# A change to a kernel

A Trainium2 kernel in Tile. Each change is traced through the code before it is run; then its result is given, and at the end why.

## The inputs

From the reference program:

~~~python
D_MODEL = 1024
BATCH = 1
SEQ = 256
DEPTH = 1
DEC_BATCH = 1
DEC_SEQ = 2048
PAST_LEN = 128
D_MIX = D_MODEL
HEAD_DIM = 64
N_Q_HEADS = (D_MIX // 2) // HEAD_DIM
N_KV_HEADS = 2
Q_PER_KV = N_Q_HEADS // N_KV_HEADS
D_ATTN = N_Q_HEADS * HEAD_DIM
D_KV = N_KV_HEADS * HEAD_DIM
D_LRU = D_MIX - D_ATTN
N_LRU_BLOCKS = 8
LRU_BLOCK = D_LRU // N_LRU_BLOCKS
LRU_C = 8.0
CONV_W = 4
CONV_PAD = (2, 1)
D_IN = D_ATTN + 2 * D_KV + 2 * D_LRU
D_FF = 4 * D_MODEL
GRID_W = 64
ROPE_HALF = HEAD_DIM // 2
ROPE_THETA = 10000.0
Q_BLOCK = 128
EPS = 1e-6
kernel_name = "hymba_rglru_axial_gqa_encoder"
_drawn_inputs = setup_inputs
def setup_inputs(seed: int = 0) -> dict:
    key = jax.random.key(seed)
    ks = jax.random.split(key, 20)
    f32 = jnp.float32
    def nrm(k, shape, scale):
        return jax.random.normal(k, shape, f32) * scale
    a0 = jax.random.uniform(ks[12], (DEPTH, 2, D_LRU), f32, minval=0.9, maxval=0.999)
    return {
        "x_prompt": nrm(ks[0], (BATCH, SEQ, D_MODEL), 1.0),
        "x_sample": nrm(ks[1], (DEC_BATCH, DEC_SEQ, D_MODEL), 1.0),
        "norm_mix_g": 1.0 + nrm(ks[2], (DEPTH, D_MODEL), 0.02),
        "w_in": nrm(ks[3], (DEPTH, D_MODEL, D_IN), D_MODEL ** -0.5),
        "q_norm_g": 1.0 + nrm(ks[4], (DEPTH, HEAD_DIM), 0.02),
        "k_norm_g": 1.0 + nrm(ks[5], (DEPTH, HEAD_DIM), 0.02),
        "conv_w": nrm(ks[6], (DEPTH, CONV_W, D_LRU), CONV_W ** -0.5),
        "conv_b": nrm(ks[7], (DEPTH, D_LRU), 0.01),
        "lru_wa": nrm(ks[8], (DEPTH, 2, N_LRU_BLOCKS, LRU_BLOCK, LRU_BLOCK), LRU_BLOCK ** -0.5),
        "lru_ba": nrm(ks[9], (DEPTH, 2, D_LRU), 0.01),
        "lru_wx": nrm(ks[10], (DEPTH, 2, N_LRU_BLOCKS, LRU_BLOCK, LRU_BLOCK), LRU_BLOCK ** -0.5),
        "lru_bx": nrm(ks[11], (DEPTH, 2, D_LRU), 0.01),
        "lru_lambda": jnp.log(a0) - jnp.log1p(-a0),
        "w_out": nrm(ks[13], (DEPTH, D_MIX, D_MODEL), D_MIX ** -0.5),
        "norm_mlp_g": 1.0 + nrm(ks[14], (DEPTH, D_MODEL), 0.02),
        "w_up": nrm(ks[15], (DEPTH, D_MODEL, D_FF), D_MODEL ** -0.5),
        "w_down": nrm(ks[16], (DEPTH, D_FF, D_MODEL), D_FF ** -0.5),
        "norm_final_g": 1.0 + nrm(ks[17], (D_MODEL,), 0.02),
    }
def setup_inputs(seed=0):
    import zlib
    import numpy as np
    out = dict(_drawn_inputs(seed))
    spreads = {}
    factors = {'norm_mix_g': 4.647,
     'q_norm_g': 8.0,
     'k_norm_g': 8.0,
     'lru_ba': 36.691,
     'lru_bx': 33.948,
     'norm_mlp_g': 10.885,
     'norm_final_g': 8.213,
     'conv_b': 6.241}
    for name, (base, spread) in spreads.items():
        noise = np.random.default_rng([zlib.crc32(name.encode()), seed]).standard_normal(out[name].shape)
        drawn = base * np.exp(spread * noise) if base else spread * noise
        out[name] = __import__('jax').numpy.asarray(drawn.astype(out[name].dtype))
    for name, factor in factors.items():
        out[name] = (out[name] * factor).astype(out[name].dtype)
    return out
~~~

## The kernel

This version passes the check below. Parts that the changes do not touch are left out, as marked.

~~~python
import itertools
import math
from contextlib import ExitStack
import numpy as np
import concourse.bass as bass
import concourse.tile as tile
from concourse import mybir
from concourse._compat import with_exitstack
from concourse.masks import make_identity
F32 = mybir.dt.float32
FR = mybir.dt.float32r
AF = mybir.ActivationFunctionType
ALU = mybir.AluOpType
AX = mybir.AxisListType
PSUM = bass.MemoryType.PSUM
P = 128
D = 1024
KC = D // P
SEQ = 256
DEC = 2048
T = SEQ + DEC
NT = 512
EPS = 1e-6
# ... lines 24 to 39 stand in the diff
V_QG, V_QGS, V_KG, V_KGS = 24, 25, 26, 27
V_CW, V_CB = 28, 44
V_BA, V_BX, V_LAM = 48, 56, 64
NV = 72
def f32(ap):
    return ap.bitcast(F32)
class Ticks:
    def __init__(self):
        self.active = []
    def spawn(self, g):
        self.active.append(g)
        return g
    def tick(self):
        for g in list(self.active):
            if next(g, self) is self:
                self.active.remove(g)
# ... lines 56 to 59 left out
def trunk(ctx, tc, xT, w_in, w_out, w_up, w_down, vecs, wa, wx, cos, sin, outT):
    nc = tc.nc
    mm = nc.tensor.matmul
    act = nc.scalar.activation
    tt = nc.vector.tensor_tensor
    stt = nc.vector.scalar_tensor_tensor
    ts = nc.vector.tensor_scalar
    gtt = nc.gpsimd.tensor_tensor
    scan = nc.vector.tensor_tensor_scan
    load = nc.sync.dma_start
    store = nc.sync.dma_start
    def loadr(out, src):
        load(f32(out), src)
    ticks = Ticks()
    tick, spawn = ticks.tick, ticks.spawn
    const = ctx.enter_context(tc.tile_pool(name="const", bufs=1))
    dram = ctx.enter_context(tc.tile_pool(name="dram", bufs=1, space=bass.MemoryType.DRAM))
    def dtile(shape, name):
        return dram.tile(shape, F32, name=name, tag=name)
    def ctile(shape, name, dt=F32):
        return const.tile(shape, dt, name=name, tag=name)
    vec = ctile([P, NV], "vec")
    load(vec, vecs)
    def vcol(i):
        return vec[:, i:i + 1]
    eps = ctile([P, 1], "eps")
# ... lines 86 to 88 left out
    ones_d = ctile([P, P], "ones_d")
    nc.vector.memset(ones_d, 1.0 / D)
    segs = [("p", 0, SEQ)] + [(f"s{i}", SEQ + NT * i, NT) for i in range(4)]
    k_d = {r: dtile([2, P, n], f"k_d{r}") for r, n in (("p", SEQ), ("s", DEC))}
    v_d = {r: dtile([P, n // P, 2, P], f"v_d{r}") for r, n in (("p", SEQ), ("s", DEC))}
    q_d = {r: dtile([4, 2, P, n], f"q_d{r}") for r, _, n in segs}
    a_d = {r: dtile([4, 2, P, n], f"a_d{r}") for r, _, n in segs}
    r_d = {r: dtile([4, 2, P, n], f"r_d{r}") for r, n in (("p", SEQ), ("s", DEC))}
    gel_d = {r: dtile([4, P, n], f"gel_d{r}") for r, n in (("p", SEQ), ("s", DEC))}
    sp_d = [[dtile([P, DEC], f"sp{i}_d{c}") for i in range(3)] for c in range(4)]
    x2_d = {r: dtile([8, P, n], f"x2_d{r}") for r, _, n in segs}
    class WStream:
# ... lines 101 to 109 left out
        def load(self, end):
            while self.at[0] < end:
                i = self.at[0]
                hi, _, first = self.saved[i]
                if first or hi is None:
                    self.f[i] = self._tile("wf", F32, i)
                    load(self.f[i], self.srcs[i])
                self.at[0] += 1
        def advance(self, now):
            self.load(min(now + self.ahead[0], len(self.srcs)))
            for st, a in list(enumerate(self.ahead))[1:]:
                while self.at[st] < min(now + a, len(self.srcs)):
                    i = self.at[st]
                    if i in self.kept:
                        tile_ = self.kept[i][st - 1]
                    else:
                        tile_ = self._tile(("wh", "wl")[st - 1], FR, i)
                    hi, lo, first = self.saved[i]
                    if st == 1:
                        self.h[i] = tile_
                        if i in self.f:
                            self.copy(i)(tile_, self.f[i])
                            if first and hi is not None:
                                store(hi, f32(tile_))
                        else:
                            loadr(tile_, hi)
                    else:
                        self.l[i] = tile_
                        f = self.f.pop(i, None)
                        if first:
                            self.sub(i)(tile_, f, f32(self.h[i]), op=ALU.subtract)
                            store(lo, f32(tile_))
                        else:
                            loadr(tile_, lo)
                    self.at[st] += 1
        def __getitem__(self, ik):
            i, k = ik
            s = slice(P * k, P * k + P)
            return self.h[i][:, s], self.l[i][:, s]
    def faster(g, every):
# ... lines 150 to 158 stand in the diff
        mm(ps, wh, xh, start=first, stop=False)
        mm(ps, wh, xl, start=False, stop=False)
        mm(ps, wl, xh, start=False, stop=last)
    def rsqrt_newton(ps, r, w, mul):
        act(r, ps, AF.Abs_reciprocal_sqrt, bias=eps)
# ... lines 164 to 172 stand in the diff
            keys += [("o", m + e, b) for b in range(2) for e in range(2)]
        keys += [(step, e) for step in up_down() for e in range(2)]
    srcs, saved, scratch = [], [], {}
    for key in keys:
        if key[0] == "i":
            w, e = w_in[key[1]], key[2]
        elif key[0] == "o":
# ... lines 180 to 183 left out
        srcs.append(halves(w)[e])
        first = key not in scratch
        if first:
            scratch[key] = [dtile([P, 512], f"w{t}_d{len(scratch)}") if t == "l" or key[0] == "i" else None
                            for t in ("h", "l")]
# ... lines 189 to 195 stand in the diff
    def mm_tile(name):
        return ps_m.tile([P, NT], F32, tag=next(banks[0]), name=name)
    half = []
    for i in range(2):
        o = ctile([P, P], f"ones_{i}", FR)
        nc.vector.memset(f32(o), 0.0)
        nc.vector.memset(f32(o[:, 64 * i:64 * i + 64]), 1.0)
        half.append(o)
# ... lines 204 to 206 left out
    def load_keys(r, k1, k2, o, n):
        for k, i in ((k1[0:64], 0), (k1[64:128], 1), (k2[0:64], 0)):
            loadr(k[:, :, o:o + n], k_d[r][i, :, o:o + n].rearrange("(a p) n -> p a n", a=2))
    def load_cat(r, t0, n, up):
        cat = []
        for i in range(4):
            c4 = up.tile([P, G, n], FR, tag=f"u{i % 2}", name=f"cat{i}")
            src = a_d[r][:, i] if i < 2 else r_d["p" if r == "p" else "s"][:, i - 2, :, t0:t0 + n]
            loadr(c4, src.rearrange("c p n -> p c n"))
            cat.append(c4)
        return cat
    with ExitStack() as c1:
        hp = c1.enter_context(tc.tile_pool(name="h1", bufs=2))
        cp = c1.enter_context(tc.tile_pool(name="c1", bufs=1))
        xs_ = right.enter_context(ExitStack())
        xp = xs_.enter_context(tc.tile_pool(name="x1", bufs=KC, side="right"))
        sb = c1.enter_context(tc.tile_pool(name="s1", bufs=1))
        sl = c1.enter_context(tc.tile_pool(name="sl1", bufs=2))
        lr = c1.enter_context(tc.tile_pool(name="lru", bufs=1))
        ps_a = c1.enter_context(tc.tile_pool(name="psa1", bufs=1, space=PSUM))
        ps_g = c1.enter_context(tc.tile_pool(name="psg1", bufs=3, space=PSUM))
        ones_h = cp.tile([P, P], F32, name="ones_h")
# ... lines 229 to 297 stand in the diff
        lam = vec[:, V_LAM:V_LAM + 8]
        lt = [ctile([P, 8], f"lt{i}") for i in range(5)]
        hrate = ctile([P, 8], "hrate")
        qrate = ctile([P, 8], "qrate")
        ts(lt[0], lam, -1.0, None, op0=ALU.mult)
        tt(lt[1], lt[0], lam, op=ALU.max)
        act(lt[1], lt[1], AF.Exp, scale=-1.0 / 16)
        for _ in range(4):
            tt(lt[1], lt[1], lt[1], op=ALU.mult)
        ts(lt[2], lt[1], 2.0, None, op0=ALU.add)
        nc.vector.reciprocal(lt[2], lt[2])
        tt(lt[1], lt[1], lt[2], op=ALU.mult)
        tt(lt[2], lt[1], lt[1], op=ALU.mult)
        ts(lt[3], lt[2], 1.0 / 17, 1.0 / 15, op0=ALU.mult, op1=ALU.add)
        for c in (13, 11, 9, 7, 5, 3, 1):
            tt(lt[3], lt[3], lt[2], op=ALU.mult)
            ts(lt[3], lt[3], 1.0 / c, None, op0=ALU.add)
        tt(lt[3], lt[3], lt[1], op=ALU.mult)
        ts(lt[4], lt[0], 0.0, None, op0=ALU.max)
        stt(out=lt[4], in0=lt[3], scalar=2.0, in1=lt[4], op0=ALU.mult, op1=ALU.add)
        ts(hrate, lt[4], -4.0, None, op0=ALU.mult)
        ts(qrate, lt[4], 2.0, None, op0=ALU.mult)
        hba = ctile([P, 16], "hba")
        ts(hba, vec[:, V_BA:V_BA + 16], 0.5, None, op0=ALU.mult)
        qkg = ctile([P, 4], "qkg")
# ... lines 323 to 329 stand in the diff
                for b in range(2):
                    store(wgf[64 * b:64 * b + 64, g, :, 64 * b:64 * b + 64],
                          src[:, 2 * c + b].rearrange("d i o -> i d o"))
            wgh = cp.tile([P, 2, 2, P], FR, tag="wgh", name="wgh", bufs=2)
# ... lines 334 to 378 stand in the diff
                load(sn[:, :pw], sin[:, p0:p0 + pw])
                q3, s3 = (t.rearrange("p (a m) -> p a m", m=pw) for t in (qq, sw[:, :w]))
                c3, n3 = (t[:, :pw].unsqueeze(1).to_broadcast([P, w // pw, pw]) for t in (ct, sn))
                stt(out=q3, in0=q3, scalar=g[:, 0:1], in1=c3, op0=ALU.mult, op1=ALU.mult)
# ... lines 383 to 407 stand in the diff
                nc.tensor.transpose(pt[:, i * P:(i + 1) * P], v[:, i * P:(i + 1) * P], ident)
            yield
            p4 = pt.rearrange("p (i f) -> p i f", f=P)
            for o in range(0, n // P, 2):
                vt = sl.tile([P, NT], FR, tag="xh", name="vt", bufs=2)
                vv = vt.rearrange("p (i k f) -> p i k f", i=2, k=2)
                for kv in range(2):
                    src = p4[:, o:o + 2, 64 * kv:64 * kv + 64]
                    hi = vv[:, :, kv, 64 - 64 * kv:128 - 64 * kv]
                    act(hi, src, AF.Copy)
                    tt(vv[:, :, kv, 64 * kv:64 * kv + 64], src, f32(hi), op=ALU.subtract)
                store(v_d[r][:, t0 // P + o:t0 // P + o + 2], f32(vv))
                yield
        def lru_gates(gates, xb, xc, gt, o, m, c):
            act(xc[:, o:o + m], xb[:, 0:m], AF.Identity, scale=vcol(V_CW + 4 * c), bias=vcol(V_CB + c))
            for j in range(1, 4):
                stt(out=xc[:, o:o + m], in0=xb[:, j:j + m], scalar=vcol(V_CW + 4 * c + j),
                    in1=xc[:, o:o + m], op0=ALU.mult, op1=ALU.add)
            xh = sl.tile([P, NT], FR, tag="xh", name="xh", bufs=2)
            act(xh[:, :m], xc[:, o:o + m], AF.Copy)
            xl = sl.tile([P, NT], FR, tag="xl", name="xl", bufs=2)
            gtt(xl[:, :m], xc[:, o:o + m], f32(xh[:, :m]), op=ALU.subtract)
            yield
            for d in range(2):
                for g in range(2):
                    ps = ps_g.tile([P, NT], F32, tag="g", name="ps_g")
                    mm3(ps[:, :m], gates[0][:, g, d, :], gates[1][:, g, d, :], xh[:, :m], xl[:, :m], True, True)
                    gi = 8 * g + 4 * d + c
# ... lines 436 to 442 stand in the diff
            s2 = lr.tile([P, 2, LW], F32, tag="s2", name="s2")
            sf, sb_ = s2[:, 0, :], s2[:, 1, :]
            left = {}
            for (xb, o, m, c) in pieces:
                if c not in gate_w:
                    while any(g in ticks.active for g in left.get(c - 2, ())):
                        yield
                    gate_w[c] = load_gates(c)
                g = lru_gates(gate_w[c], xb, xc, [[af, ab], [vf, vb]], o, m, c)
                next(g)
                convs[gen] -= 1
                left.setdefault(c, []).append(spawn(g))
                yield
            while any(g in ticks.active for l in left.values() for g in l):
                yield
            for (a, s, v, d) in ((af, sf, vf, 0), (ab, sb_, vb, 1)):
                for (o, m, c, _) in groups:
                    q = slice(4 * d + c, 4 * d + c + 1)
                    act(s[:, o:o + m], a[:, o:o + m], AF.Tanh, scale=qrate[:, q], bias=qrate[:, q])
                    act(a[:, o:o + m], a[:, o:o + m], AF.Exp, scale=hrate[:, q], bias=hrate[:, q])
                stt(out=v[:, :w], in0=v[:, :w], scalar=1.0, in1=xc[:, :w], op0=ALU.add, op1=ALU.mult)
            yield
            act(s2[:, :, :w], s2[:, :, :w], AF.Sqrt, scale=0.25)
            for (a, s, v) in ((af, sf, vf), (ab, sb_, vb)):
                stt(out=s[:, :w], in0=a[:, :w], scalar=1.0, in1=s[:, :w], op0=ALU.add, op1=ALU.mult)
                gtt(s[:, :w], s[:, :w], v[:, :w], op=ALU.mult)
            yield
            for (o, m, c, carry) in groups:
                scan(sf[:, o:o + m], af[:, o:o + m], sf[:, o:o + m], 0.0 if carry is None else carry,
                     op0=ALU.mult, op1=ALU.add)
# ... lines 473 to 479 stand in the diff
            for c in range(4):
                ge = sb.tile([P, NT], F32, tag="b", name="ge", bufs=3)
                load(ge[:, :SEQ], gel_d["p"][c])
                lru_out(sl, r_d["p"][c], ge[:, :SEQ], *[t[:, SEQ * c:SEQ * c + SEQ] for t in done], 0.0)
                yield
        def lru_sample(c, xb, hf, gen):
            gate_w.pop(c, None)
            mine = cuts[2:] if hf else cuts[:2]
            t0 = mine[0][0]
            n = sum(m for _, m in mine)
            done = []
            yield from lru([(xb[:, o - t0:], o - t0, m, c) for o, m in mine],
                           [(0, n, c, cfw[:, c:c + 1] if hf else None)], n, done, gen)
            if hf == 0:
                nc.vector.tensor_copy(cfw[:, c:c + 1], done[2][:, n - 1:n])
            for d, t in zip(sp_d[c], done):
# ... lines 496 to 501 left out
            rh = pool.tile([P, NT], FR, tag="xh", name="rh", bufs=2)
# ... lines 503 to 507 left out
        def attention_p(heads):
            def xa(name, dt=FR):
                return xp.tile([P, NT], dt, tag="xa", name=name)
            k1, k2, vv = [xp.tile([P, NT], FR, tag="xb", name=t) for t in ("k1p", "k2p", "vvp")]
# ... lines 512 to 517 left out
            for j in heads:
                o_sb = xp.tile([P, NT], F32, tag="xb", name="osbp")
                accs = []
                for kv in range(2):
                    rows = slice(64 * kv, 64 * kv + 64)
                    other = slice(64 - 64 * kv, 128 - 64 * kv)
                    qd, ql = xa("qdp"), xa("qlp")[0:65]
# ... lines 525 to 529 left out
                        s = ps_m.tile([P, NT], F32, tag="m2", name="s_mxp")
# ... lines 531 to 535 left out
                    pm = ps_m.tile([P, NT], F32, tag="m2", name="pmp")
# ... lines 537 to 540 left out
                    pfs, parts = [], []
                    for c in range(2):
                        ks = slice(c * P, (c + 1) * P)
                        s = ps_m.tile([P, NT], F32, tag="m2", name="s_tp")
                        mm(s, k1[:, kv, ks], qd, start=True, stop=False)
                        mm(s, k2[0:65, kv, ks], ql, start=False, stop=True)
                        pf = xa("pfp", F32)
# ... lines 548 to 556 left out
                    po = ps_m.tile([P, NT], F32, tag="m2", name="pop")
# ... lines 558 to 560 left out
                    act(sh[rows, :], po[other, :], AF.Copy)
                    tt(o_sb[rows, :], po[rows, :], sh[rows, :], op=ALU.add)
                    ah, al = [xp.tile([P, NT], FR, tag="xb", name=t) for t in ("ahp", "alp")]
                    act(ah, pfs[1], AF.Copy)
                    tt(al, pfs[1], f32(ah), op=ALU.subtract)
                    accs += [(half[kv], ah), (half[kv], al)]
                    yield
                pden = ps_m.tile([P, NT], F32, tag="m2", name="pdenp")
                for i, (hv, t) in enumerate(accs):
                    mm(pden, hv, t, start=i == 0, stop=i == 3)
                rc = xa("rcp", F32)
                nc.vector.reciprocal(rc, pden)
                gtt(o_sb, o_sb, rc, op=ALU.mult)
                yield
                oh, ol = xa("ohp"), xa("olp")
                act(oh, o_sb, AF.Copy)
# ... lines 577 to 583 stand in the diff
        queue = []
        closed = []
        def lru_worker():
            while queue or not closed:
                if queue:
# ... lines 589 to 644 stand in the diff
                    xs_.close()
                    u_p2 = right.enter_context(tc.tile_pool(name="up2", bufs=2, side="right"))
                    h_p2 = right.enter_context(tc.tile_pool(name="hp2", bufs=1, side="right"))
                    cat = load_cat("p", 0, SEQ, u_p2)
                if 6 <= m < 10:
                    c = m - 6
                    gen = 1 + c + 4 * hf
                    while convs.get(gen - 2):
                        tick()
                    xb = lr.tile([P, XW], F32, tag="xb", name="xb", bufs=2)
                    if hf == 0:
                        nc.vector.memset(xb[:, 0:2], 0.0)
                        off = 2
                    else:
                        nc.vector.tensor_copy(xb[:, 0:4], tail[:, c, :])
                        nc.vector.memset(xb[:, 1028:1029], 0.0)
# ... lines 661 to 681 stand in the diff
                    convs[gen] = 3 if hf else 2
# ... lines 683 to 696 stand in the diff
        banks[0] = itertools.cycle(("m0", "m1"))
        sm = c2.enter_context(tc.tile_pool(name="m2", bufs=1))
        kvp = c2.enter_context(tc.tile_pool(name="kv", bufs=1))
        qp = c2.enter_context(tc.tile_pool(name="q2", bufs=2))
        pp = c2.enter_context(tc.tile_pool(name="p2", bufs=3))
        sb = c2.enter_context(tc.tile_pool(name="s2", bufs=2))
        ps_s = c2.enter_context(tc.tile_pool(name="pss", bufs=2, space=PSUM))
        ps_x = c2.enter_context(tc.tile_pool(name="psx", bufs=1, space=PSUM))
        kv_s = [kvp.tile([P, 2, DEC], FR, tag="k1", name="k1"), kvp.tile([65, 2, DEC], FR, tag="k2", name="k2"),
                kvp.tile([P, DEC // P, 320], FR, tag="vv", name="vv2")]
# ... lines 707 to 717 left out
        for r, _, _ in segs[1:]:
# ... lines 719 to 725 left out
        def load_q(u):
            _, _, _, q, _, nj = units[u]
# ... lines 728 to 731 left out
        def load_ql(u):
            _, _, _, q, _, nj = units[u]
            ql = qp.tile([65, NT], FR, tag="ql", name="ql2")
# ... lines 735 to 737 left out
        def guard(u):
# ... lines 739 to 742 left out
            ql = load_ql(u)
# ... lines 744 to 762 left out
        def finish(u, accs, o_sb, sd):
            _, _, _, _, out, nj = units[u]
# ... lines 765 to 775 left out
            oh = sb.tile([P, NT], FR, tag="dh", name="oh", bufs=2)
            act(oh, o_sb, AF.Copy)
            ol = sb.tile([P, NT], FR, tag="dl", name="ol", bufs=2)
# ... lines 779 to 785 left out
        def combine(u, po, pq, acc):
# ... lines 787 to 789 left out
            if kv == 0:
                pair[:] = [sb.tile([P, NT], F32, tag="osb", name="osb", bufs=1),
                           sb.tile([P, NT], F32, tag="sd", name="sd", bufs=1), []]
# ... lines 793 to 799 left out
            ah = sb.tile([P, NT], FR, tag="dh", name="dh", bufs=2)
            act(ah, acc, AF.Copy)
            al = sb.tile([P, NT], FR, tag="dl", name="dl", bufs=2)
# ... lines 803 to 808 left out
        def attention():
# ... lines 810 to 813 left out
            for u, (kvt, nk, kv, _, _, _) in enumerate(units):
                nkc = nk // P
                k1, k2, vv = kvt
                qd, ql = qt.pop(u)
                g = guard(u + 1) if u + 1 < len(units) else iter(())
                acc = sb.tile([P, NT], F32, tag="acc2", name="acc2", bufs=2)
                po = ps_x.tile([P, NT], F32, tag="o", name="po")
                pq = ps_m.tile([P, NT], F32, tag="m2", name="pq")
# ... lines 822 to 836 left out
        def values(u, po, pq, acc, vv, kv, nkc, qd, ql, k1, k2):
            p = {}
            whole, part = 192 * kv, 64 + 64 * kv
            for c in range(nkc + LAG):
                if c < nkc:
                    ks = slice(c * P, (c + 1) * P)
# ... lines 843 to 900 left out
        def final(r, t0, n, ys, r2):
            acc = sm.tile([P, NT], F32, tag="accf", name="accf", bufs=1)
# ... lines 903 to 913 left out
            rr = sm.tile([P, NT], F32, tag="accf", name="r3", bufs=1)
# ... lines 915 to 943 left out
        def last_end(t0, s, ys, sums):
# ... lines 945 to 949 left out
            rr = sm.tile([P, NT], F32, tag="xr", name="rl", bufs=2)[:, s]
# ... lines 951 to 958 left out
        def mlp(r, t0, n, hp, up, yp, cat, last=False):
            hh = hp.tile([P, KC, n], FR, tag="hh", name="h2h")
            hl = hp.tile([P, KC, n], FR, tag="hl", name="h2l")
            acc = sm.tile([P, NT], F32, tag="r2", name="accm", bufs=1)
# ... lines 963 to 1005 left out
            if last:
                uh, ul = us[NG - 1]
                for o in range(0, n, n // 2):
                    s = slice(o, o + n // 2)
                    sq = sm.tile([P, NT], F32, tag="accf", name="sql", bufs=1)
# ... lines 1011 to 1022 left out
        def lru_back(ob):
            for c in range(4):
                init = 0.0
                for t0, m in reversed(cuts):
                    s = slice(t0, t0 + m)
                    ts_ = [ob.tile([P, NT], F32, tag=t, name=t, bufs=2)[:, :m] for t in ("ab", "ub", "hf", "ge")]
                    for d, t in zip(sp_d[c] + [gel_d["s"][c]], ts_):
                        load(t, d[:, s])
                    ab, ub, hf, ge = ts_
# ... lines 1032 to 1045 left out
        hp = c2.enter_context(tc.tile_pool(name="h2", bufs=1))
        yp = c2.enter_context(tc.tile_pool(name="y2", bufs=8))
        up = c2.enter_context(tc.tile_pool(name="u2", bufs=2))
        for b, (r, t0, n) in list(enumerate(segs))[1:]:
# ... lines 1050 to 1052 left out
        ticks.drain()
# ... lines 1054 to 1066 left out
def _constants():
    pos = np.arange(DEC)
# ... lines 1069 to 1106 left out
def kernel(**inputs):
# ... lines 1108 to 1112 left out
    for name in _INS:
        arrays[f"in_{name}_dram"] = lay[name]
        args.append(nc.dram_tensor(f"in_{name}_dram", lay[name].shape, mybir.dt.from_np(lay[name].dtype),
                                   kind="ExternalInput").ap())
    args.append(nc.dram_tensor("out_0_dram", (D, T), F32, kind="ExternalOutput").ap())
# ... lines 1118 to 1122 left out
~~~

## The check

Each version is built for the chip and then run in the instruction-level simulator with its race detector on. The run must end, and the outputs must be finite and agree with the reference within bounds. A version can fail by a data race, a semaphore race, a deadlock, NaN or inf, wrong values, a read of memory that it has not written, or a refusal by the build. The simulator fills memory that was never written with NaN and refuses most reads of bytes that still belong to an earlier tile. Tile gives a tile its slot at its first write; tiles of one tag take their slots in the order in which the code first writes them, while other ready work may be reordered; a deadlock over slots is found when the kernel is built.

## Change 1, to the kernel above

~~~diff
--- before.py
+++ after.py
@@ -24,16 +24,16 @@
 NFF = 32
 G = 4
 NG = NFF // G
-NORM_AT = 9
+RAW_AT = 11
 EVERY = 5
 LRU_EVERY = 1
 EVAC = 300
-ORDER_S = [6, 0, 2, 7, 13, 12, 8, 4, 1, 3, 11, 5, 9, 10]
-ORDER_T = [4, 5, 0, 6, 1, 10, 8, 2, 11, 7, 3, 12, 9, 13]
+ORDER_S = [0, 6, 1, 7, 2, 8, 3, 9, 4, 5, 10, 11, 12, 13]
+ORDER_T = [6, 4, 5, 7, 0, 1, 8, 2, 3, 9, 10, 11, 12, 13]
 AHEAD = [4, 3, 3]
 WBUFS = [3, 3, 3]
 POOL_SUB = 3
-PA_AT = [1, 1]
+PA_AT = 2
 PA_END = 12
 SWAP16 = [(i + 16) % 32 for i in range(32)]
 V_GMIX, V_GMLP, V_GFIN = 0, 8, 16
@@ -150,9 +150,9 @@
         for i, _ in enumerate(g):
             if i % (every + 1) != every:
                 yield
-    def evac(dst, src):
+    def evac(dst, src, r):
         with tc.high_priority(offset=EVAC):
-            act(dst, src, AF.Copy)
+            tt(dst, src, r, op=ALU.mult)
     def halves(src):
         return [src[:, 0:512], src[:, 512:1024]]
     def mm3(ps, wh, wl, xh, xl, first, last):
@@ -164,9 +164,8 @@
         mul(w, r, r, op=ALU.mult)
         stt(out=w, in0=ps, scalar=EPS, in1=w, op0=ALU.add, op1=ALU.mult)
         stt(out=r, in0=w, scalar=3.0, in1=r, op0=ALU.subtract, op1=ALU.mult)
-    order_p = [6, 7, 8, 9, 10, 11, 12, 13, 0, 1, 2, 3, 4, 5]
     order_s, order_t = ORDER_S, ORDER_T
-    keys = [("i", m, e) for m in order_p + order_s + order_t for e in range(2)]
+    keys = [("i", m, e) for m in order_s + order_t for e in range(2)]
     n1 = len(keys)
     for _ in segs:
         for m in range(0, KC, 2):
@@ -189,7 +188,7 @@
         saved.append((*scratch[key], first))
     nb = (len(srcs) - n1) // len(segs)
     wp = ctx.enter_context(tc.tile_pool(name="w", bufs=1))
-    ws = WStream(wp, srcs, saved, AHEAD, WBUFS, lambda i: nc.vector.tensor_copy if i < n1 else nc.scalar.copy,
+    ws = WStream(wp, srcs, saved, AHEAD, WBUFS, lambda i: nc.vector.tensor_copy if i < 6 else nc.scalar.copy,
                  lambda i: gtt if n1 <= i < n1 + nb and i % POOL_SUB else tt)
     ps_m = ctx.enter_context(tc.tile_pool(name="psm", bufs=1, space=PSUM))
     banks = [itertools.cycle(("m0", "m1", "m2"))]
@@ -229,69 +228,81 @@
         nc.vector.memset(ones_h, 0.0)
         nc.vector.memset(ones_h[0:64, 0:64], 1.0 / 64)
         nc.vector.memset(ones_h[64:128, 64:128], 1.0 / 64)
-        def load_x(t0, n, tag):
-            xs = []
+        def load_x(t0, n, xs):
             for k in range(KC):
-                x = xp.tile([P, NT], F32, tag=tag, name="x")
-                load(x[:, :n], xT[k * P:(k + 1) * P, t0:t0 + n])
-                xs.append(x)
+                load(xs[k], xT[k * P:(k + 1) * P, t0:t0 + n])
             return xs
-        def norm1(xs, n):
-            ps = ps_a.tile([P, 2, NT], F32, tag="st", name="ps_n")
-            if n == SEQ:
-                for k in range(KC):
-                    s = xs[k][:, SEQ:2 * SEQ]
-                    act(s, xs[k][:, :n], AF.Square)
-                    mm(ps[:, 0, :n], ones_d, s, start=k == 0, stop=k == KC - 1)
-            else:
-                yield from norm_acc(xs, n, ps)
-            yield
-            r = sb.tile([P, NT], F32, tag="acc", name="r1")
-            w = sb.tile([P, NT], F32, tag="sq", name="w1")
-            rsqrt_newton(ps[:, 0, :n], r[:, :n], w[:, :n], tt)
-            ts(r[:, :n], r[:, :n], -0.5, None, op0=ALU.mult)
-            yield
-            if n == SEQ:
-                return r
+        def x_tiles(tag):
+            return [xp.tile([P, NT], F32, tag=tag, name="x") for _ in range(KC)]
+        def split(xs, hh, hl):
             for k in range(KC):
-                gtt(xs[k][:, :n], xs[k][:, :n], r[:, :n], op=ALU.mult)
+                act(hh[k], xs[k], AF.Identity, scale=vcol(V_GMIX + k))
+                stt(out=hl[k], in0=xs[k], scalar=vcol(V_GMIX + k), in1=f32(hh[k]), op0=ALU.mult, op1=ALU.subtract)
                 if k % 2:
                     yield
-        def norm1_split(xs, n, out, r=None):
-            while not sets:
-                yield
-            sets.pop()
-            hh = hp.tile([P, KC, NT], FR, tag="hh", name="hh")
-            hl = hp.tile([P, KC, NT], FR, tag="hl", name="hl")
-            out.append((hh, hl))
-            for k in range(KC):
-                x = xs[k]
-                if r is not None:
-                    tt(x[:, :n], x[:, :n], r[:, :n], op=ALU.mult)
-                act(hh[:, k, :n], x[:, :n], AF.Identity, scale=vcol(V_GMIX + k))
-                stt(out=hl[:, k, :n], in0=x[:, :n], scalar=vcol(V_GMIX + k), in1=f32(hh[:, k, :n]),
-                    op0=ALU.mult, op1=ALU.subtract)
-        def norm_acc(xs, n, ps):
+        def squares(xs, n):
             acc = sb.tile([P, NT], F32, tag="acc", name="acc")
             for k in range(KC):
-                x = xs[k]
                 if k == 0:
-                    act(acc[:, :n], x[:, :n], AF.Square)
+                    act(acc[:, :n], xs[k], AF.Square)
                 else:
-                    s = sb.tile([P, NT], F32, tag="sq", name="sq")
-                    act(s[:, :n], x[:, :n], AF.Square)
+                    s = sb.tile([P, NT], F32, tag="b", name="sq", bufs=3)
+                    act(s[:, :n], xs[k], AF.Square)
                     gtt(acc[:, :n], acc[:, :n], s[:, :n], op=ALU.add)
                 if k % 2:
                     yield
+            return acc
+        def roots(acc, n, r):
+            ps = ps_a.tile([P, 2, NT], F32, tag="st", name="ps_n")
             mm(ps[:, 0, :n], ones_d, acc[:, :n], start=True, stop=True)
-        sets = [0, 1]
-        xs_p = load_x(0, SEQ, "xa")
+            yield
+            w = sb.tile([P, NT], F32, tag="b", name="w1", bufs=3)
+            rsqrt_newton(ps[:, 0, :n], r, w[:, :n], tt)
+            ts(r, r, -0.5, None, op0=ALU.mult)
+            yield
+        def r_tile():
+            return sb.tile([P, NT], F32, tag="r1", name="r1", bufs=2)
+        def h_tiles():
+            hs = [hp.tile([P, KC, NT], FR, tag=t, name=t) for t in ("hh", "hl")]
+            return [[h[:, k, :] for k in range(KC)] for h in hs]
+        LW = 1026
+        sets = []
+        h_p = [[], []]
+        for i in range(2):
+            for _ in range(KC // 2):
+                t = xp.tile([P, NT], FR, tag="xa", name="hp")
+                h_p[i] += [t[:, :SEQ], t[:, SEQ:]]
+        h_s, r_s = [], []
+        r_p = sb.tile([P, SEQ], F32, tag="rp", name="rp")
+        xs_p = []
+        for _ in range(2):
+            t = sb.tile([P, 1024], F32, tag="a", name="x_p", bufs=2)
+            xs_p += [t[:, SEQ * k:SEQ * k + SEQ] for k in range(4)]
+        load_x(0, SEQ, xs_p)
+        ws.load(2)
+        xs0 = load_x(SEQ, NT, x_tiles("xb"))
         ws.load(AHEAD[0])
-        h_p = []
-        def enter_p():
-            r = yield from norm1(xs_p, SEQ)
-            yield from norm1_split(xs_p, SEQ, h_p, r)
-        for _ in enter_p():
+        xs1 = []
+        for tag in ("xc", "af", "ab", "vf"):
+            t = lr.tile([P, LW], F32, tag=tag, name="x1")
+            xs1 += [t[:, :NT], t[:, NT:2 * NT]]
+        load_x(SEQ + NT, NT, xs1)
+        def start():
+            yield from split(xs_p, *h_p)
+            ws.advance(0)
+            acc = yield from squares(xs_p, SEQ)
+            h = h_tiles()
+            yield from split(xs0, *h)
+            h_s.append(h)
+            yield from roots(acc, SEQ, r_p)
+            h = h_tiles()
+            yield from split(xs1, *h)
+            h_s.append(h)
+            for xs in (xs0, xs1):
+                acc = yield from squares(xs, NT)
+                r_s.append(r_tile())
+                yield from roots(acc, NT, r_s[-1])
+        for _ in start():
             pass
         CUT = 1022
         cuts = [(0, NT), (NT, CUT - NT)] + [(CUT + 342 * i, 342) for i in range(3)]
@@ -323,7 +334,15 @@
         ts(qkg[:, 0:2], vec[:, V_QG:V_QG + 2], -0.0625, None, op0=ALU.mult)
         ts(qkg[:, 2:4], vec[:, V_KG:V_KG + 2], -0.5, None, op0=ALU.mult)
         ts(gfin, vec[:, V_GFIN:V_GFIN + 8], -0.5, None, op0=ALU.mult)
+        g_d = [[dtile([P, 512], f"g{t}_d{c}") for t in "hl"] for c in range(4)]
+        gate_split = set()
         def load_gates(c):
+            if c in gate_split:
+                parts = [cp.tile([P, 2, 2, P], FR, tag=t, name=t, bufs=2) for t in ("wgh", "wgl")]
+                for t, d in zip(parts, g_d[c]):
+                    loadr(t.rearrange("p g d n -> p (g d n)"), d)
+                return parts
+            gate_split.add(c)
             wgf = sl.tile([P, 512], F32, tag="gz", name="wgf", bufs=2).rearrange("p (g d n) -> p g d n", g=2, d=2)
             nc.vector.memset(wgf, 0.0)
             for g, src in enumerate((wa, wx)):
@@ -334,45 +353,44 @@
             act(wgh, wgf, AF.Copy)
             wgl = cp.tile([P, 2, 2, P], FR, tag="wgl", name="wgl", bufs=2)
             tt(wgl, wgf, f32(wgh), op=ALU.subtract)
+            for t, d in zip((wgh, wgl), g_d[c]):
+                store(d, f32(t).rearrange("p g d n -> p (g d n)"))
             return wgh, wgl
         def project(i, h, n):
             ps = mm_tile("ps_in")
             for k in range(KC):
-                mm3(ps[:, :n], *ws[2 * i + k // 4, k % 4], h[0][:, k, :n], h[1][:, k, :n], k == 0, k == KC - 1)
+                mm3(ps[:, :n], *ws[2 * i + k // 4, k % 4], h[0][k], h[1][k], k == 0, k == KC - 1)
                 if k == 3:
                     tick()
             tick()
             return ps
-        def do_gelu(dst, n, ps):
+        def do_gelu(dst, n, ps, r):
             y = sl.tile([P, NT], F32, tag="gy", name="gy", bufs=2)
             z = sl.tile([P, NT], F32, tag="gz", name="gz", bufs=2)
-            evac(y[:, :n], ps[:, :n])
-            act(z[:, :n], y[:, :n], AF.Square)
-            ts(z[:, :n], z[:, :n], 0.044715, 1.0, op0=ALU.mult, op1=ALU.add)
-            yield
-            gtt(z[:, :n], z[:, :n], y[:, :n], op=ALU.mult)
+            evac(y[:, :n], ps[:, :n], r)
+            act(z[:, :n], y[:, :n], AF.Square, scale=math.sqrt(0.044715))
+            yield
+            stt(out=z[:, :n], in0=z[:, :n], scalar=1.0, in1=y[:, :n], op0=ALU.add, op1=ALU.mult)
             yield
             act(z[:, :n], z[:, :n], AF.Tanh, scale=math.sqrt(2.0 / math.pi))
             yield
             stt(out=z[:, :n], in0=z[:, :n], scalar=1.0, in1=y[:, :n], op0=ALU.add, op1=ALU.mult)
             store(dst, z[:, :n])
-        def do_qk(q, g, n, m, pos, outs):
+        def do_qk(qs, g, m, pos, outs):
             ps = ps_a.tile([P, 2, NT], F32, tag="st", name="ps_q")
-            pf = ps.rearrange("p a n -> p (a n)")[:, :n]
-            for o in range(0, n, NT):
-                w = min(NT, n - o)
+            w = qs[0].shape[1]
+            pf = ps.rearrange("p a n -> p (a n)")[:, :w * len(qs)]
+            for i, qq in enumerate(qs):
                 s = sb.tile([P, NT], F32, tag="b", name="qs", bufs=3)
-                act(s[:, :w], q[:, o:o + w], AF.Square)
-                mm(pf[:, o:o + w], ones_h, s[:, :w], start=True, stop=True)
+                act(s[:, :w], qq, AF.Square)
+                mm(pf[:, w * i:w * i + w], ones_h, s[:, :w], start=True, stop=True)
             yield
             r = sb.tile([P, 1024], F32, tag="r", name="rq")
-            act(r[:, :n], pf, AF.Abs_reciprocal_sqrt, bias=eps)
-            for o in range(0, n, NT):
-                w = min(NT, n - o)
+            act(r[:, :w * len(qs)], pf, AF.Abs_reciprocal_sqrt, bias=eps)
+            for i, qq in enumerate(qs):
                 sw = sb.tile([P, NT], F32, tag="b", name="qsw", bufs=3)
-                qq = q[:, o:o + w]
                 nc.vector.stream_shuffle(sw[:, :w], qq, SWAP16)
-                p0, pw = pos + (o if m > SEQ else 0), min(m, w)
+                p0, pw = pos + (w * i if m > SEQ else 0), min(m, w)
                 ct = sb.tile([P, NT], F32, tag="ct", name="ct")
                 sn = sb.tile([P, NT], F32, tag="sn", name="sn")
                 load(ct[:, :pw], cos[:, p0:p0 + pw])
@@ -383,25 +401,23 @@
                 stt(out=s3, in0=s3, scalar=g[:, 1:2], in1=n3, op0=ALU.mult, op1=ALU.mult)
                 gtt(qq, qq, sw[:, :w], op=ALU.add)
                 t = sb.tile([P, NT], F32, tag="b", name="wq", bufs=3)
-                rr = r[:, o:o + w]
-                gtt(t[:, :w], rr, rr, op=ALU.mult)
-                stt(out=t[:, :w], in0=pf[:, o:o + w], scalar=EPS, in1=t[:, :w], op0=ALU.add, op1=ALU.mult)
+                rr = r[:, w * i:w * i + w]
+                act(t[:, :w], rr, AF.Square)
+                stt(out=t[:, :w], in0=pf[:, w * i:w * i + w], scalar=EPS, in1=t[:, :w], op0=ALU.add, op1=ALU.mult)
                 stt(out=rr, in0=t[:, :w], scalar=3.0, in1=rr, op0=ALU.subtract, op1=ALU.mult)
                 yield
-                tt(qq, qq, rr, op=ALU.mult)
-                for oo, ww, dh, dl in outs:
-                    if oo < o or oo >= o + w:
-                        continue
+                gtt(qq, qq, rr, op=ALU.mult)
+                for o, ww, dh, dl in outs[i]:
                     qh = sl.tile([P, NT], FR, tag="xh", name="qh", bufs=2)
-                    act(qh[:, :ww], q[:, oo:oo + ww], AF.Copy)
+                    act(qh[:, :ww], qq[:, o:o + ww], AF.Copy)
                     ql = sl.tile([P, NT], FR, tag="xl", name="ql", bufs=2)
-                    tt(ql[:, :ww], q[:, oo:oo + ww], f32(qh[:, :ww]), op=ALU.subtract)
+                    tt(ql[:, :ww], qq[:, o:o + ww], f32(qh[:, :ww]), op=ALU.subtract)
                     store(dh, f32(qh[:, :ww]))
                     store(dl, f32(ql[:, :ww]))
                 yield
-        def do_v(r, t0, n, ps):
+        def do_v(r, t0, n, ps, root):
             v = sl.tile([P, NT], F32, tag="gy", name="v", bufs=2)
-            evac(v[:, :n], ps[:, :n])
+            evac(v[:, :n], ps[:, :n], root)
             yield
             pt = ps_g.tile([P, NT], F32, tag="g", name="pt")
             for i in range(n // P):
@@ -436,7 +452,6 @@
                     act(gt[g][d][:, o:o + m], ps[:, :m], AF.Tanh, scale=0.5, bias=hba[:, gi:gi + 1])
                 yield
         gate_w = {}
-        LW = 1026
         convs = {}
         def lru(pieces, groups, w, done, gen):
             xc, af, ab, vf, vb = [lr.tile([P, LW], F32, tag=t, name=t) for t in ("xc", "af", "ab", "vf", "vb")]
@@ -473,7 +488,7 @@
             done += [ab, sb_, sf]
         def lru_prompt(xb):
             done = []
-            yield from lru([(xb[:, c, :], SEQ * c, SEQ, c) for c in range(4)],
+            yield from lru([(xb[c], SEQ * c, SEQ, c) for c in range(4)],
                            [(SEQ * c, SEQ, c, None) for c in range(4)], 4 * SEQ, done, 0)
             while len(gelus["p"]) < 4 or any(g in ticks.active for g in gelus["p"]):
                 yield
@@ -577,7 +592,7 @@
                 tt(ol, o_sb, f32(oh), op=ALU.subtract)
                 for i, t in enumerate((oh, ol)):
                     store(a_d["p"][j:j + 2, i].rearrange("j p n -> p j n"), f32(t).rearrange("p (j n) -> p j n", j=2))
-        XW = 4 * (SEQ + 3)
+        XW = 1036
         gelus = {"p": [], "s": []}
         tail = ctile([P, 4, 4], "tail")
         cfw = ctile([P, 4], "cfw")
@@ -589,56 +604,41 @@
                     yield from queue.pop(0)
                 yield
         spawn(lru_worker())
-        h_s = []
-        xs0 = load_x(SEQ, NT, "xb")
-        xs1 = load_x(SEQ + NT, NT, "xa")
-        def norms(items):
-            for xs in items:
-                yield from norm1(xs, NT)
-            for xs in items:
-                yield from norm1_split(xs, NT, h_s)
-        spawn(norms([xs0, xs1]))
-        xb = lr.tile([P, XW], F32, tag="xb", name="xb_p", bufs=2)
-        xb4 = xb.rearrange("p (c n) -> p c n", c=4)
-        nc.vector.memset(xb4[:, :, 0:2], 0.0)
-        nc.vector.memset(xb4[:, :, SEQ + 2:SEQ + 3], 0.0)
-        qs = sb.tile([P, 1024], F32, tag="a", name="q_p", bufs=2)
-        for i, m in enumerate(order_p):
-            ws.advance(2 * i)
-            ps = project(i, h_p[0], SEQ)
-            if 6 <= m < 10:
-                evac(xb4[:, m - 6, 2:2 + SEQ], ps[:, :SEQ])
-                if m == 9:
-                    convs[0] = 4
-                    queue.append(lru_prompt(xb4))
-            elif m >= 10:
-                gelus["p"].append(spawn(do_gelu(gel_d["p"][m - 10], SEQ, ps)))
-            elif m < 4:
-                evac(qs[:, SEQ * m:SEQ * m + SEQ], ps[:, :SEQ])
-                if m == 3:
-                    spawn(do_qk(qs, qkg[:, 0:2], 1024, SEQ, 0,
-                                [(SEQ * j, SEQ, q_d["p"][j, 0], q_d["p"][j, 1]) for j in range(4)]))
-            elif m == 4:
-                ks = sb.tile([P, 1024], F32, tag="a", name="k_p", bufs=2)
-                evac(ks[:, :SEQ], ps[:, :SEQ])
-                spawn(do_qk(ks, qkg[:, 2:4], SEQ, SEQ, 0, [(0, SEQ, k_d["p"][0], k_d["p"][1])]))
-            else:
-                spawn(do_v("p", 0, SEQ, ps))
-        sets.append(0)
+        def enter(xs, t):
+            acc = yield from squares(xs, NT)
+            while not sets:
+                yield
+            sets.pop(0)
+            h = h_tiles()
+            r = r_tile()
+            yield from split(xs, *h)
+            h_s.append(h)
+            yield from roots(acc, NT, r)
+            r_s.append(r)
+        entering = []
+        def enter_all():
+            while len(h_s) < 4:
+                while not entering:
+                    yield
+                xs, t = entering.pop(0)
+                yield from enter(xs, t)
+        spawn(enter_all())
+        xb_p, q_p = [], []
+        pa = None
         for hf in range(2):
+            tiles = [("s", 2 * hf, NT * 2 * hf), ("s", 2 * hf + 1, NT * (2 * hf + 1))]
+            if hf == 0:
+                tiles = [("p", None, 0)] + tiles
             for ii, m in enumerate((order_s, order_t)[hf]):
-                i = len(order_p) + hf * len(order_s) + ii
+                i = hf * len(order_s) + ii
+                end = ii == len(order_s) - 1
                 ws.advance(2 * i)
-                if hf == 0 and ii == NORM_AT:
-                    while pa in ticks.active:
-                        tick()
-                    banks[0] = itertools.cycle(("m0", "m1", "m2"))
-                    nxt = [load_x(SEQ + NT * t, NT, tag) for t, tag in ((2, "xb"), (3, "xa"))]
-                    spawn(norms(nxt))
-                if ii == PA_AT[hf]:
+                if hf == 0 and ii == RAW_AT:
+                    entering.append((load_x(SEQ + 2 * NT, NT, x_tiles("xb")), 2))
+                if hf == 1 and ii == PA_AT:
                     banks[0] = itertools.cycle(("m0", "m1"))
-                    pa = spawn(attention_p([2 * hf]))
-                if hf and ii == PA_END:
+                    pa = spawn(attention_p([0, 2]))
+                if hf == 1 and ii == PA_END:
                     while pa in ticks.active:
                         tick()
                     banks[0] = itertools.cycle(("m0", "m1", "m2"))
@@ -661,21 +661,56 @@
                         off = 4
                 if m <= 4:
                     qs = sb.tile([P, 1024], F32, tag="a", name="qk", bufs=2)
-                for t in range(2):
-                    t0 = 1024 * hf + NT * t
-                    while len(h_s) <= 2 * hf + t:
+                for r, t, t0 in tiles:
+                    if t is None:
+                        ps = project(i, h_p, SEQ)
+                        root = r_p
+                        if 6 <= m < 10:
+                            x = xp.tile([P, NT], F32, tag="xb", name="xb_p")
+                            xb_p.append(x)
+                            nc.vector.memset(x[:, 0:2], 0.0)
+                            nc.vector.memset(x[:, SEQ + 2:SEQ + 3], 0.0)
+                            evac(x[:, 2:2 + SEQ], ps[:, :SEQ], root)
+                            if len(xb_p) == 4:
+                                convs[0] = 4
+                                queue.append(lru_prompt(xb_p))
+                        elif m >= 10:
+                            gelus["p"].append(spawn(do_gelu(gel_d["p"][m - 10], SEQ, ps, root)))
+                        elif m == 5:
+                            spawn(do_v("p", 0, SEQ, ps, root))
+                        elif m == 4:
+                            k = xp.tile([P, NT], F32, tag="xb", name="k_p")[:, :SEQ]
+                            evac(k, ps[:, :SEQ], root)
+                            spawn(do_qk([k], qkg[:, 2:4], SEQ, 0, [[(0, SEQ, k_d["p"][0], k_d["p"][1])]]))
+                        else:
+                            if m % 2 == 0:
+                                q_p.append(xp.tile([P, NT], F32, tag="xb", name="q_p"))
+                            o = SEQ * (m % 2)
+                            evac(q_p[-1][:, o:o + SEQ], ps[:, :SEQ], root)
+                            if m == 3:
+                                spawn(do_qk(q_p, qkg[:, 0:2], SEQ, 0,
+                                            [[(SEQ * e, SEQ, q_d["p"][2 * j + e, 0], q_d["p"][2 * j + e, 1])
+                                              for e in range(2)] for j in range(2)]))
+                        if end:
+                            entering.append((load_x(SEQ + 3 * NT, NT, x_tiles("xa")), 3))
+                        continue
+                    while len(h_s) <= t:
                         tick()
-                    ps = project(i, h_s[2 * hf + t], NT)
-                    if ii == len(order_s) - 1:
+                    ps = project(i, h_s[t], NT)
+                    if end:
                         sets.append(t)
+                    while len(r_s) <= t:
+                        tick()
+                    root = r_s[t]
+                    o = NT * (t % 2)
                     if 6 <= m < 10:
-                        evac(xb[:, off + NT * t:off + NT * t + NT], ps)
+                        evac(xb[:, off + o:off + o + NT], ps, root)
                     elif m >= 10:
-                        spawn(do_gelu(gel_d["s"][m - 10, :, t0:t0 + NT], NT, ps))
+                        spawn(do_gelu(gel_d["s"][m - 10, :, t0:t0 + NT], NT, ps, root))
                     elif m == 5:
-                        spawn(do_v("s", t0, NT, ps))
+                        spawn(do_v("s", t0, NT, ps, root))
                     else:
-                        evac(qs[:, NT * t:NT * t + NT], ps)
+                        evac(qs[:, o:o + NT], ps, root)
                 if 6 <= m < 10:
                     if hf == 0:
                         nc.vector.tensor_copy(tail[:, c, :], xb[:, 2 + 1020:2 + 1024])
@@ -683,14 +718,13 @@
                     queue.append(lru_sample(c, xb, hf, gen))
                 elif m <= 4:
                     outs = []
-                    for t in range(2):
+                    for _, t, t0 in tiles[-2:]:
                         if m == 4:
-                            t0 = 1024 * hf + NT * t
-                            outs.append((NT * t, NT, k_d["s"][0, :, t0:t0 + NT], k_d["s"][1, :, t0:t0 + NT]))
+                            outs.append([(0, NT, k_d["s"][0, :, t0:t0 + NT], k_d["s"][1, :, t0:t0 + NT])])
                         else:
-                            outs.append((NT * t, NT, q_d[f"s{2 * hf + t}"][m, 0], q_d[f"s{2 * hf + t}"][m, 1]))
+                            outs.append([(0, NT, q_d[f"s{t}"][m, 0], q_d[f"s{t}"][m, 1])])
                     g = qkg[:, 2:4] if m == 4 else qkg[:, 0:2]
-                    spawn(do_qk(qs, g, 1024, 1024, 1024 * hf, outs))
+                    spawn(do_qk([qs[:, :NT], qs[:, NT:]], g, 1024, 1024 * hf, outs))
         closed.append(True)
         ticks.drain()
     with ExitStack() as c2:
~~~

### Trace

1. The hunks, in order.
- Constants: `NORM_AT` becomes `RAW_AT = 11`; new `ORDER_S`/`ORDER_T`; `PA_AT = 2`.
- `evac` becomes a VectorE multiply of PSUM by `r`.
- `order_p` leaves `keys`; the WStream copy lambda changes at `i < 6`.
- Norm block: `split`, `squares`, `roots`, `enter`; tags `acc`, `b`, `r1`, `rp`, `hh`, `hl`; `h_p` is in `xa`, `x1` tiles are in `xc/af/ab/vf`.
- `load_gates`: second and later calls per `c` reload `wgh`/`wgl` from `g_d`.
- `project`, `do_gelu`, `do_qk`, `do_v`: new operands and root.
- `LW` moves up; `lru_prompt` takes a list of tiles.
- Main loop: the prompt tile is processed inside half 0, before the two sample tiles; `xb_p`, `q_p`, `k_p` use tag `xb` of `xp`.

2. Math of the deferred norm. `rsqrt_newton` gives w·r with w = (v+eps)r²−3, about −2r, and `ts(r, r, -0.5...)` restores the positive root. `split` applies only the gain, so the projection is linear in x and `evac` multiplies by the per-column root. `ones_d` broadcasts the sum over all partitions, so the `[P, n]` root matches the PSUM columns. Values agree. For the gelu, Square with scale sqrt(0.044715) gives 0.044715y², then (z+1)·y, as before.

3. Operand rules. `evac` reads one PSUM and one SBUF tensor on VectorE, which is legal. `gtt(qq, qq, rr)` has SBUF operands only. `act(t, rr, Square)` is SBUF. In `do_qk`, two pieces of w=512 fill both banks of `st`; the prompt's `q_p` has two 512 pieces, `k_p` one of 256. Each matmul stays within one bank.

4. Startup tiles. `h_p`: 2·4 = 8 tiles of `xa`, the pool has `bufs=KC` = 8. `xs0`: 8 of `xb`. `xs1`: four lru tiles of 1026 columns, each giving two 512 slices, 1024 ≤ 1026. `xs_p`: two `a` tiles of four 256 slices. All readers are traced in `start()` before later tiles of those tags. `r_s` and `h_s` reach length 2 there, so the sample waits for t=0,1 close.

5. Tag `xb` of `xp` in half 0. First writes: q_p (m=0), xb_p (6), xb_p (7), q_p (2), xb_p (8), xb_p (9), k_p: 7 tiles after the 8 of `xs0`, whose readers are all earlier. Then 8 more at ii=11; the second of them must wait until one of those 7 tiles is released. Could `squares` hold a `b` slot that `do_qk` needs? The prompt `do_qk` is spawned at ii=6, and six project ticks per ii advance it past its about six yields before ii=11. The `k_p` one is spawned at ii=8, with the same margin. This holds.

6. Order of the LRU work. In half 0, m=6 (ii=1) queues `lru_sample(0)`, m=7 (ii=3) `lru_sample(1)`, m=8 (ii=5) `lru_sample(2)`. At m=9 (ii=7) the prompt tile comes first: `len(xb_p) == 4`, so `queue.append(lru_prompt(xb_p))`, then `lru_sample(3)`. The worker runs `yield from queue.pop(0)`, so the order is s0, s1, s2, prompt, s3 on every tick schedule. Before the change the prompt was first.

7. What does that do to `gate_w`? `lru_sample` begins with `gate_w.pop(c, None)`; `lru_prompt` has no pop. `lru` loads only under `if c not in gate_w`. By hand:
- s0: pops 0, loads g0: `wgh` slot A, `wgl` slot A.
- s1: pops 1, loads g1: slot B.
- s2: pops 2, loads g2. `bufs=2`, so its first write, `act(wgh, wgf, AF.Copy)`, needs g0's or g1's slot released.
- prompt: pieces c=0..3. Keys 0, 1, 2 are present, so `lru_gates(gate_w[0], ...)` issues matmuls that read the g0 tiles.
- Under the old order the prompt found an empty dict, loaded all four in turn behind the `left.get(c - 2)` guard, and each sample then popped its key.

8. Consequence of the late read. A tile's release depends on all its accessors, so g0's release includes the prompt's c=0 matmuls. Then g2's first write waits for those matmuls. Can they run before s2? Their moving operand `xh` comes from the prompt's `xc`. `xc` is an `lr` tag with `bufs=1`, so the prompt's first write to it waits for s2's `xc` to be released. The last readers of that tile include `stt(out=v[:, :w], in0=v..., in1=xc...)` in s2, where `v` is written by the Tanh of s2's gate matmuls, which read g2. The chain is g2 write → g0 release → prompt matmul c=0 → prompt `xc` → s2 release of `xc` → s2 gates → g2 write: a closed cycle. Priority or reordering does not open it, since every edge is data or a slot.

9. Is there a line that removes keys 0 and 1 after their samples? The end of `lru_sample`, after `for d, t in zip(sp_d[c], done):`, is left out. The pop at the function's head would be needless if one stood there, and all printed lines of `lru`, `lru_prompt` and the worker hold none. `gate_split` does not help: it is tested only when `load_gates` is called, and the call is skipped.

10. `g_d` reload path. `loadr(t.rearrange(...), d)` in half 1 reads what `store(d, ...)` wrote in half 0, a tracked DRAM tile of `[P, 512]`, 2·2·128 = 512 columns. Shapes match.

11. Trace-time loops. For c=1, gen 2 reads `convs.get(0)`, which is unset, so there is no wait; half 1 c=0 waits for `convs[3]`, drained by s2; c=1 waits for `convs[4]`, reached after the prompt ends, and its four gelus are spawned by ii=13. `sets` gets 0 and 1 at ii=13, so `enter` proceeds for t=2 and t=3. Tracing ends; the fault is in slots, not in Python.

12. Weighing. The math, operand rules and DRAM path hold. The one fault is the prompt reading gate tiles of c=0 and c=1 after a third tile of a two-slot tag was created, and it is independent of timing. With release tied to all accessors, the forecast is a slot cycle found when the kernel is built. The residual doubt is the unprinted tail of `lru_sample`.

Verdict before the run: it deadlocks (chance of passing: 13 in 100).

### Result

The version deadlocked.

~~~text
DeadlockException: Deadlock detected!
Tile x_2799 (needed by I-2807, InstDMACopy from kernel.py::233) is waiting for a slot of tag 'xa' of pool 'x1' (bufs=8); all of that tag's slots are held by hp_348, hp_349, hp_350, hp_351, hp_352, hp_353, hp_354, hp_355.
Tile wgh_1562 (needed by I-1563, InstActivation from kernel.py::353) is waiting for a slot of tag 'wgh' (without tag= or offset=, a tile's tag is its name) of pool 'c1' (bufs=2); all of that tag's slots are held by wgh_1227, wgh_893.
Tile xc_1848 (needed by I-1854, InstActivation from kernel.py::438) is waiting for a slot of tag 'xc' (without tag= or offset=, a tile's tag is its name) of pool 'lru' (bufs=1); all of that tag's slots are held by xc_1550.
Tile qh_1699 (needed by I-1700, InstActivation from kernel.py::412) is waiting for a slot of tag 'xh' of pool 'sl1' (bufs=2); all of that tag's slots are held by xh_1572, xh_1592.
Tile xb_3468 (needed by I-3469, InstTensorCopy from kernel.py::659) is waiting for a slot of tag 'xb' (without tag= or offset=, a tile's tag is its name) of pool 'lru' (bufs=2); all of that tag's slots are held by xb_1759, xb_2900.
Tile x_2504 (needed by I-2512, InstDMACopy from kernel.py::233) is waiting for a slot of tag 'xb' of pool 'x1' (bufs=8); all of that tag's slots are held by k_p_2067, q_p_1271, q_p_648, x_2503, xb_p_1101, xb_p_1436, xb_p_1831, xb_p_767.
Tile hh_2861 (needed by I-2864, InstActivation from kernel.py::239) is waiting for a slot of tag 'hh' (without tag= or offset=, a tile's tag is its name) of pool 'h1' (bufs=2); all of that tag's slots are held by hh_460, hh_486.
Tile ct_3438 (needed by I-3440, InstDMACopy from kernel.py::396) is waiting for a slot of tag 'ct' (without tag= or offset=, a tile's tag is its name) of pool 's1' (bufs=1); all of that tag's slots are held by ct_3365.
[cut]
~~~

## Trying a fix

Steps 6 to 8 found this: `wgh_1562` is the third `wgh` tile, `wgh_893` and `wgh_1227` hold both slots, and `xc_1848` waits for `xc_1550`. `lru_prompt` must forget earlier gates and load its own; its entry is the one place needed. The message is cut.

~~~diff
--- before.py
+++ after.py
@@ -488,4 +488,5 @@
             done += [ab, sb_, sf]
         def lru_prompt(xb):
+            gate_w.clear()
             done = []
             yield from lru([(xb[c], SEQ * c, SEQ, c) for c in range(4)],
~~~

With `gate_w` empty, the prompt reloads gates 0 to 2 from `g_d` and splits gate 3; the guard on `left.get(c - 2, ())` covers its third and fourth loads, and `lru_sample` 3 still pops its key. The convolutions that read `xb_p` should be traced before the `xb` loads at `RAW_AT`, since `xc_1848` closely follows `xb_p_1831`. A second slot fault or race hidden by the first, in left-out lines, is the remaining risk, and a moderate one. Chance of passing: 82 in 100.

The patched version passed the check.

The run confirms that `gate_w.clear()` opens the cycle and that no second fault stops the check; the patched version was not run on a chip. The patch cures the fault and keeps the change's queue order and `g_d` reload. It gives up reuse of sample 2's gates, which are reloaded for the prompt. Popping each key after the `yield from lru(...)` in `lru_sample` is another place, untested.

## Why change 1 failed

A slot is freed only after every accessor of its tile, so a dictionary hit on an older gate tile extends that tile's hold to the late reader. The slot waits in the message agree with this rule, and the prompt's reads of keys 0 and 1 are such hits. Before the change `lru_prompt` was queued first, on an empty `gate_w`, and each sample popped its own key before loading.

On a chip. The build stops while the instructions are being ordered, so no program exists and nothing reaches a chip.

The trace in hindsight. Steps 6 to 8 decided it. Step 8 follows only c=0's tile; c=1's is held the same way by the prompt's read, which step 12 names.

Step 4's "All readers are traced in `start()`" is false for `h_p`: its readers include the `project(i, h_p, SEQ)` calls of half 0, though these too are traced before the next `xa` tiles. Step 5's "about six yields" is 1 + 2·2 = 5 for `do_qk` on `q_p` and 3 on `k_p`, so its margin stands. Its count of seven tiles plus one is confirmed by `x_2503` holding the eighth slot while `x_2504` waits. Its "This holds" tested only `do_qk`, not the prompt's convolutions that read the four `xb_p` tiles; the patched version builds, so those do not block by themselves.

Step 9's claim that the pop at the head of `lru_sample` would be needless beside a pop at its end is false: the head pop also drops the keys that `lru_prompt` leaves in `gate_w`, and `lru_prompt` has no pop of its own.

Step 9 also left a doubt about the left-out end of `lru_sample`; the deadlock, and its end once `lru_prompt` clears the dictionary, settle it.

To carry over. When work that shares a cache of pool tiles is moved behind other users, list which keys remain at its new place and count the tiles of that tag first written since. A hit on an older tile keeps its slot held until the late reader, which may itself wait on the newer tile's user.
